# A change to a kernel

A Trainium2 kernel in raw Bass. Each change is traced through the code before it is run; then its result is given, and at the end why.

## The inputs

From the reference program:

~~~python
D_MODEL = 1024
BATCH = 1
SEQ = 512
DEPTH = 2
D_MIX = D_MODEL
GROUP = D_MIX // 4
HEAD_DIM = 64
N_HEADS = GROUP // HEAD_DIM
D_IN = 10 * GROUP
CONV_WIDTH = 31
RET_CHUNK = 128
RET_ROT_THETA = 10000.0
MOBA_BLOCK = 256
MOBA_TOPK = 3
MOBA_QCHUNK = 64
ROPE_THETA = 500000.0
ROT_DIM = HEAD_DIM // 4
POOL_WINDOWS = (2, 4, 8, 16)
POOL_GROUP = GROUP // len(POOL_WINDOWS)
D_FF = -(-8 * D_MODEL // (3 * 256)) * 256
NEG = -1e30
kernel_name = "hybrid_parallel_conv_ret_moba_pool"
_drawn_inputs = setup_inputs
def setup_inputs(seed: int = 0) -> dict:
    key = jax.random.key(seed)
    ks = jax.random.split(key, 24)
    f32 = jnp.float32
    nrm = lambda k, shp, sc: jax.random.normal(k, shp, f32) * sc
    L = DEPTH
    return {
        "x": nrm(ks[0], (BATCH, SEQ, D_MODEL), 1.0),
        "attn_pre_g": 1.0 + nrm(ks[1], (L, D_MODEL), 0.05),
        "w_in": nrm(ks[2], (L, D_MODEL, D_IN), D_MODEL ** -0.5),
        "conv_w": nrm(ks[3], (L, CONV_WIDTH, GROUP), CONV_WIDTH ** -0.5),
        "conv_b": nrm(ks[4], (L, GROUP), 0.02),
        "conv_ln_g": 1.0 + nrm(ks[5], (L, GROUP), 0.05),
        "conv_ln_b": nrm(ks[6], (L, GROUP), 0.02),
        "ret_gn_g": 1.0 + nrm(ks[7], (L, GROUP), 0.05),
        "ret_gn_b": nrm(ks[8], (L, GROUP), 0.02),
        "pool_w": nrm(ks[9], (L, len(POOL_WINDOWS), POOL_GROUP, POOL_GROUP), POOL_GROUP ** -0.5),
        "pool_b": nrm(ks[10], (L, GROUP), 0.02),
        "pool_scale": 1.0 + nrm(ks[11], (L, GROUP), 0.1),
        "w_out": nrm(ks[12], (L, D_MIX, D_MODEL), D_MIX ** -0.5),
        "attn_post_g": 1.0 + nrm(ks[13], (L, D_MODEL), 0.05),
        "ffn_pre_g": 1.0 + nrm(ks[14], (L, D_MODEL), 0.05),
        "w_gate": nrm(ks[15], (L, D_MODEL, D_FF), D_MODEL ** -0.5),
        "w_up": nrm(ks[16], (L, D_MODEL, D_FF), D_MODEL ** -0.5),
        "w_down": nrm(ks[17], (L, D_FF, D_MODEL), D_FF ** -0.5),
        "ffn_post_g": 1.0 + nrm(ks[18], (L, D_MODEL), 0.05),
    }
def setup_inputs(seed=0):
    import zlib
    import numpy as np
    out = dict(_drawn_inputs(seed))
    spreads = {}
    factors = {'conv_ln_b': 4.734, 'ret_gn_b': 5.349, 'pool_b': 2.938}
    for name, (base, spread) in spreads.items():
        noise = np.random.default_rng([zlib.crc32(name.encode()), seed]).standard_normal(out[name].shape)
        drawn = base * np.exp(spread * noise) if base else spread * noise
        out[name] = __import__('jax').numpy.asarray(drawn.astype(out[name].dtype))
    for name, factor in factors.items():
        out[name] = (out[name] * factor).astype(out[name].dtype)
    return out
~~~

## The kernel

This version passes the check below. Parts that the changes do not touch are left out, as marked.

~~~python
import math
from contextlib import ExitStack
import concourse.bass as bass
from concourse import mybir
F32 = mybir.dt.float32
F16 = mybir.dt.float16
BF16 = mybir.dt.bfloat16
I32 = mybir.dt.int32
ALU = mybir.AluOpType
ACT = mybir.ActivationFunctionType
AX_X = mybir.AxisListType.X
P = 128
DM = 1024
S = 512
L = 2
KT = DM // P
HALF = S // 2
NT = S // P
G = DM // 4
HD = 64
NH = G // HD
CW = 31
# ... lines 23 to 26 left out
PARTS = 4
# ... lines 28 to 30 left out
W_SCALE = 1024.0
A_SCALE = 32.0
UNSCALE = 1.0 / (W_SCALE * A_SCALE)
# ... lines 34 to 43 stand in the diff
DN0 = GU0 + N_GU
SLOTS = DN0 + N_DN
# ... lines 46 to 60 left out
FIRST_OF = {slot: min(UNIT_AT[slot, t] for t in TILES) for slot in range(SLOTS)}
# ... lines 62 to 68 stand in the diff
TICKS = 0
for slot, tiles in UNITS:
    TICK0.append(TICKS)
    TICKS += 2 * KT if slot < OUT0 or GU0 <= slot < DN0 else 4
# ... lines 73 to 106 stand in the diff
                   ("lng", 2), ("lnb", 2), ("gng", 2), ("gnb", 2), ("pb", 2), ("ps", 2)):
    PAR[name] = PAR_COLS
# ... lines 109 to 116 stand in the diff
    PARX_COLS += cols
CST = {}
# ... lines 119 to 125 left out
def trunk_program(nc, x, weights, params, gains, pool_w, consts, out):
    with ExitStack() as ctx:
        def sb(name, shape, dt=F32):
            return ctx.enter_context(nc.sbuf_tensor(name, shape, dt))
# ... lines 130 to 133 left out
        R = sb("R", [P, 2048])
# ... lines 135 to 140 stand in the diff
        E = sb("E", [P, 4672])
        cst = sb("cst", [P, CST_COLS])
# ... lines 143 to 149 stand in the diff
            at = CST[name]
# ... lines 151 to 153 left out
        ident16, neg16 = C("ident16").bitcast(BF16), C("neg16").bitcast(BF16)
        fT = U[:, :].bitcast(F16).rearrange("p (h f t) -> p h f t", h=2, f=FT)
        def carve(buf, sizes):
            at, got = 0, []
            for n in sizes:
                got.append(buf[:, at:at + n])
                at += n
            return got
# ... lines 162 to 164 left out
        ubuf = ubuf_w.rearrange("p (c t) -> p c t", c=2)
        rv = rv_w.rearrange("p (t c) -> p t c", t=NT)
        mv = mv_w.rearrange("p (t c) -> p t c", t=NT)
        mqk = mqk_w.rearrange("p (q t c) -> p q t c", q=2, t=2)
        mkT = mkT_w.rearrange("p (c t) -> p c t", c=2)
        mqT = mqT_w.rearrange("p (b c t) -> p b c t", b=2, c=2)
        osb = o_w.rearrange("p (t c) -> p t c", t=2)
        th = th_w.rearrange("p (c t) -> p c t", c=2)
        qk_w, rT_w, sm_w = carve(R, [2 * 2 * G, 4 * P, 4 * P])
# ... lines 174 to 180 stand in the diff
        t2 = t2_w.rearrange("p (c t) -> p c t", c=2)
# ... lines 182 to 186 left out
        rz = rz_w.rearrange("p (c t) -> p c t", c=2)
        cn = cn_w.rearrange("p (t c) -> p t c", t=2)
        ybuf = yb_w.rearrange("p (c t) -> p c t", c=2)
# ... lines 190 to 193 left out
        fbuf = R[:, 2 * S:4 * S].rearrange("p (b t) -> p b t", b=2)
# ... lines 195 to 201 stand in the diff
            return slice(P * tiles[0], P * (tiles[-1] + 1))
        def tok(t):
            return slice(P * t, P * (t + 1))
        def b256(b):
            return bank[b][:, :].rearrange("p (c t) -> p c t", c=2)
        def b128(b):
            return bank[b][:, :].rearrange("p (c t) -> p c t", c=4)
        def par_col(l, name, c):
            return par[:, l, PAR[name] + c:PAR[name] + c + 1]
        def px(l, name, c):
            return parx[:, l, PARX[name] + c:PARX[name] + c + 1]
# ... lines 213 to 225 left out
        setup_done = sem("setup_done")
        y_sq = sem("y_sq")
        x_upd = sem("x_upd")
        x_sq = sem("x_sq")
        xn_sb = sem("xn_sb")
        hT_ps = sem("hT_ps")
# ... lines 232 to 234 left out
        hb_sb = sem("hb_sb")
# ... lines 236 to 245 left out
        retN_sb = sem("retN_sb")
        retY_ps = sem("retY_ps")
        ret_z = sem("ret_z")
        rg_th = sem("rg_th")
        ret_g = sem("ret_g")
        ret_y32 = sem("ret_y32")
        ret_hi = sem("ret_hi")
        ret_y = sem("ret_y")
        conv_sb = sem("conv_sb")
        convT_ps = sem("convT_ps")
        conv_rs = sem("conv_rs")
        convN_sb = sem("convN_sb")
# ... lines 258 to 260 left out
        conv_y32 = sem("conv_y32")
        conv_hi = sem("conv_hi")
        conv_y = sem("conv_y")
        pool_u = sem("pool_u")
# ... lines 265 to 267 left out
        pool_hi = sem("pool_hi")
        pool_y = sem("pool_y")
# ... lines 270 to 272 left out
        mv_sb = sem("mv_sb")
        mT_ps = sem("mT_ps")
        mkT_sb = sem("mkT_sb")
        mS_ps = sem("mS_ps")
        mM = sem("mM")
        mP = sem("mP")
        mPT_ps = sem("mPT_ps")
        mPT_sb = sem("mPT_sb")
        mPV = sem("mPV")
        mO_sb = sem("mO_sb")
        mY_ps = sem("mY_ps")
        moba_hi = sem("moba_hi")
        moba_y = sem("moba_y")
# ... lines 286 to 299 left out
        def hs(l, s):
            return 2 * l + s + 1
        def ts(l, t):
            return NT * l + t + 1
        def ths(l, t, h):
            return NH * (NT * l + t) + h + 1
        def fno(l, f, t):
            return len(HIDDEN) * l + HIDDEN_AT[(f, t)] + 1
        def unit_bank(slot, s):
            return UNIT_AT[(slot, 2 * s)] % 4
# ... lines 310 to 315 left out
        def yno(kind, l, t):
            return NT * (2 * l + (kind == "fpost")) + t
        def xno(kind, l, t):
            return NT * (2 * l + (kind == "fpre")) + t
# ... lines 320 to 323 left out
        def _(sp):
# ... lines 325 to 330 left out
            for n in range(PARTS * L * SLOTS):
# ... lines 332 to 341 left out
                if n == 3 * PARTS - 1:
                    sp.dma_start(cst[:, P:], consts[:, P:]).then_inc(consts_in, 16)
                    sp.wait_ge(dve_tick, 1)
                    for i in range(L):
# ... lines 346 to 356 stand in the diff
                    gain_load(2, l)
                    if l + 1 < L:
                        sp.wait_ge(xn_sb, xno("fpre", l, NT - 1) + 1)
                        gain_load(1, l + 1)
            for t in range(NT):
# ... lines 362 to 368 stand in the diff
            for l in range(L):
                for name, source, cols, scale in PARX_FROM:
# ... lines 371 to 376 stand in the diff
                nc.gpsimd.tensor_tensor(pbs, pbs, par[:, l, PAR["ps"]:PAR["ps"] + 2],
                                        ALU.mult).then_inc(setup_done, 1)
        @block.tensor
        def _(pe):
            mm = nc.tensor.matmul
            freed_by = [None] * 8
            def take(b, sem, value):
                if freed_by[b] is not None:
                    pe.wait_ge(*freed_by[b])
                freed_by[b] = (sem, value)
# ... lines 387 to 393 left out
            def last_read(l, slot, s):
                if slot >= GU0:
                    return f_sb, fno(l, slot - GU0, 2 * s)
# ... lines 397 to 403 stand in the diff
                if FIRST_OF[slot] == i:
                    pe.wait_ge(lo_split, PARTS * (l * SLOTS + slot + 1))
# ... lines 406 to 408 left out
                pre = {0: "pre", GU0: "fpre"}.get(slot)
# ... lines 410 to 424 left out
                elif wide:
# ... lines 426 to 429 left out
                    for c in range(2):
                        for k in range(KT):
                            between(KT * c + k)
                            cols = slice(P * c, P * (c + 1))
                            last = split3(dst[c], [w[0][:, k, cols], w[1][:, k, cols]],
                                          [hT[:, 0, k, span(tiles)], hT[:, 1, k, span(tiles)]],
                                          k == 0, k == KT - 1, True)
# ... lines 437 to 448 stand in the diff
                        for m in range(2):
# ... lines 450 to 463 left out
            def rows_of(h):
                return slice(HD * (h % 2), HD * (h % 2) + HD)
# ... lines 466 to 528 left out
            def moba_T(l, t):
                pe.wait_ge(mrot, hs(l, t // 2))
                take(4, mkT_sb, ts(l, t))
                for q in range(2):
# ... lines 533 to 549 stand in the diff
                for j in range(t + 1):
                    last = transpose(b128(5)[:, j, :], pr[:, h % 2, tok(j)])
                last.then_inc(mPT_ps, 1)
# ... lines 553 to 565 left out
            def moba_stage(l, s, k):
                def th_of(g, i):
                    return 2 * s + g // 2, 2 * (g % 2) + i
                if 1 <= k <= 4:
# ... lines 570 to 576 stand in the diff
# ... lines 577 to 608 left out
        def _(act):
# ... lines 610 to 614 left out
                act.wait_ge(unit_done, tile_no(l, OUT0 + N_OUT - 1 if kind == "post" else SLOTS - 1, t))
# ... lines 616 to 626 left out
            def h_hi_of(kind, l, t):
                act.wait_ge(hT_ps, xno(kind, l, t) + 1)
                copy(hT[:, 0, :, tok(t)], pair(t).rearrange("p (k t) -> p k t", k=KT),
                     A_SCALE / RN).then_inc(h_hi, 1)
# ... lines 631 to 649 stand in the diff
            def conv_scale(l, s):
                act.wait_ge(conv_rs, hs(l, s))
# ... lines 652 to 658 stand in the diff
                    o = osb[:, i // NH, HD * (i % NH):HD * (i % NH + 1)]
                    affine(o, o, rsy[:, i:i + 1], nmr[:, i:i + 1]).then_inc(retN_sb, 1)
            def ret_affine(l, s):
                act.wait_ge(retY_ps, hs(l, s))
                if hs(l, s) > 1:
                    act.wait_ge(ret_y, hs(l, s) - 1)
                for c in range(2):
# ... lines 666 to 685 stand in the diff
            def from_unit(l, slot, s, dst, done):
                act.wait_ge(unit_done, unit_no(l, slot, s))
                copy(dst, b256(unit_bank(slot, s)), UNSCALE).then_inc(done, 1)
            def ret_T_copy(l, t):
                act.wait_ge(retT_ps, ts(l, t))
                if l or t:
                    act.wait_ge(retO_ps, ts(l, t) - 1)
                copy(rT, b128(4)).then_inc(retT_sb, 1)
# ... lines 694 to 698 left out
            def moba_in(l, s, q):
                slot, done = ((MQ, mq_sb), (MK, mk_sb))[q]
                act.wait_ge(unit_done, unit_no(l, slot, s))
                if l or s:
                    act.wait_ge(mT_ps, ts(l, 2 * s) - 1)
                copy(mqk[:, q, :, :], b256(unit_bank(slot, s)),
                     UNSCALE * (HD ** -0.5 if q == 0 else 1.0)).then_inc(done, 1)
            def m_T_copy(l, t):
                act.wait_ge(mT_ps, ts(l, t))
                if ts(l, t) > 2:
                    act.wait_ge(mS_ps, ths(l, t, 3) - 2 * NH)
                if l:
                    act.wait_ge(mS_ps, ths(l - 1, NT - 1, NH - 1))
                copy(mqT[:, t % 2, :, :], b128(4)[:, 0:2, :]).then_inc(mqT_sb, 1)
                copy(mkT[:, :, tok(t)], b128(4)[:, 2:4, :]).then_inc(mkT_sb, 1)
# ... lines 714 to 730 left out
            def m_stage(l, s, k):
                def th_of(g, i):
                    return 2 * s + g // 2, 2 * (g % 2) + i
                if 1 <= k <= 4:
                    m_PT_copy(l, *th_of(k - 1, 0))
                if k <= 3:
                    m_exp(l, *th_of(k, 0))
                    m_exp(l, *th_of(k, 1))
                if 1 <= k <= 4:
                    m_PT_copy(l, *th_of(k - 1, 1))
# ... lines 741 to 782 left out
            for l in range(L):
                z = l * SLOTS
                if l:
# ... lines 786 to 790 left out
                    h_hi_of("pre", l, 3)
# ... lines 792 to 860 stand in the diff
                square_y("post", l, 1)
# ... lines 862 to 889 left out
        def _(dve):
            V = nc.vector
            ticks = [0]
            def tick(ins):
                ins.then_inc(dve_tick, 1)
                ticks[0] += 1
                return ticks[0]
            def after(n=None):
                dve.wait_ge(dve_tick, ticks[0] if n is None else n)
            def rsqrt(cols, fill=None):
# ... lines 900 to 902 left out
                for step, c in enumerate((-3.0, -12.0, -768.0)):
# ... lines 904 to 920 left out
                    ins = V.scalar_tensor_tensor(out=yy, in0=tt, scalar=c, in1=yy, op0=ALU.add, op1=ALU.mult)
# ... lines 922 to 962 left out
            def norm_x(kind, l, t):
                n = xno(kind, l, t)
                r = rstd(4 + t, (x_sq, n + 1))
                if t == 0:
# ... lines 967 to 972 stand in the diff
                dve.wait_ge(h_hi, xno(kind, l, t) + 1)
# ... lines 974 to 976 left out
            def lo_of(src, ready, kt, l, s, scale, done):
                dve.wait_ge(ready, hs(l, s))
                V.scalar_tensor_tensor(out=ycat[:, 1, kt:kt + 2, half(s)], in0=src, scalar=scale,
                                       in1=ycat[:, 0, kt:kt + 2, half(s)], op0=ALU.mult,
                                       op1=ALU.subtract).then_inc(done, 1)
            def glu(l, s):
                dve.wait_ge(unit_done, unit_no(l, CONV_A, s))
                dve.wait_ge(glu_th, hs(l, s))
                at = CW - 1 + HALF * s
                V.scalar_tensor_tensor(out=hbuf[:, :, at:at + HALF], in0=th, scalar=1.0,
                                       in1=b256(unit_bank(CONV_A, s)), op0=ALU.add,
                                       op1=ALU.mult).then_inc(hb_sb, 1)
            tap_tick = [0, 0]
            taps_done = {}
            def conv(l, s, n):
                if (l, s) not in taps_done:
                    taps_done[(l, s)] = 0
# ... lines 994 to 1003 stand in the diff
                        after(tap_tick[c])
                        ins = V.scalar_tensor_tensor(out=cacc[:, c, :], in0=src, scalar=w,
# ... lines 1006 to 1008 left out
                    else:
# ... lines 1010 to 1019 stand in the diff
                    tick(V.bn_stats(cst_st[:, 6 * t:6 * t + 6], b256(5)[:, t, :]))
                after()
                for t in range(2):
# ... lines 1023 to 1036 stand in the diff
                dve.wait_ge(conv_z, 2 * hs(l, s))
                V.scalar_tensor_tensor(out=ybuf, in0=th, scalar=1.0, in1=ybuf, op0=ALU.add,
                                       op1=ALU.mult).then_inc(conv_y32, 1)
# ... lines 1040 to 1063 left out
                scratch_read[:] = [(rot_done, 2 * hs(l, s) - 1 + q)]
# ... lines 1065 to 1070 stand in the diff
                    ins = rotate(u, u, table("mc", s, 8), table("ms", s, 8), 2 * NH, 8)
                    if q == 0:
                        scratch_read[:] = [(dve_tick, tick(ins))]
                    else:
                        ins.then_inc(mrot, 1)
                        scratch_read[:] = [(mrot, hs(l, s))]
            def ret_mask(l, t):
                dve.wait_ge(retS_ps, ts(l, t))
                if l or t:
                    dve.wait_ge(retO_ps, ts(l, t) - 1)
                smv = sm.rearrange("p (c two) t -> p two c t", two=2)
                for e, b in ((0, 6), (1, 4)):
                    V.tensor_tensor(smv[:, e, :, :], b128(b)[:, 0:2, :],
                                    tri.unsqueeze(1).to_broadcast([P, 2, P]), ALU.mult).then_inc(retS_sb, 1)
            def ret_state(l, t):
# ... lines 1086 to 1090 left out
                for i in range(2):
                    r = slice(HD * i, HD * i + HD)
                    ins = V.tensor_tensor(state[r, :, r], state[r, :, r], b128(6)[r, 0:2, r], ALU.add)
# ... lines 1094 to 1097 left out
            def ret_norm(l, s, fill=None):
# ... lines 1099 to 1110 left out
# ... lines 1111 to 1126 stand in the diff
# ... lines 1127 to 1129 left out
                at = 16 + HALF * s
# ... lines 1131 to 1147 left out
                for i, (r, c, v) in enumerate(sums_):
                    ins = V.scalar_tensor_tensor(out=pooled[r, c, :], in0=v, scalar=1.0 / WINDOWS[i],
# ... lines 1150 to 1154 left out
            def m_max(l, t, h):
                i = ths(l, t, h)
                dve.wait_ge(mS_ps, i)
                if i > 8:
                    dve.wait_ge(mP, i - 8)
                c = (i - 1) % 8
                V.tensor_reduce(nms[:, c:c + 1], bank[(4, 6)[h % 2]][:, 0:P * (t + 1)], AX_X, ALU.max,
                                negate=True).then_inc(mM, 1)
# ... lines 1163 to 1211 left out
            for l in range(L):
# ... lines 1213 to 1221 left out
                else:
# ... lines 1223 to 1310 stand in the diff
                norm_y("post", l, 1)
# ... lines 1312 to 1374 left out
def kernel(x, attn_pre_g, w_in, conv_w, conv_b, conv_ln_g, conv_ln_b, ret_gn_g, ret_gn_b, pool_w, pool_b,
# ... lines 1376 to 1380 left out
    weights = np.empty((L, SLOTS, P, SLOT), np.float32)
# ... lines 1382 to 1388 stand in the diff
    weights[:, GU0:DN0] = gu.transpose(0, 3, 2, 1, 4, 5).reshape(L, N_GU, P, SLOT)
# ... lines 1390 to 1410 left out
~~~

## The check

Each version is built for the chip and then run in the instruction-level simulator with its race detector on. The run must end, and the outputs must be finite and agree with the reference within bounds. A version can fail by a data race, a semaphore race, a deadlock, NaN or inf, wrong values, a read of memory that it has not written, or a refusal by the build. The simulator fills memory that was never written with NaN and refuses most reads of bytes that still belong to an earlier tile.

## Change 1, to the kernel above

~~~diff
--- before.py
+++ after.py
@@ -34,10 +34,10 @@
 RSQRT_MAGIC = float(0x5F3759DF)
 RS = -8192.0
 RN = -1024.0 / 27.0
-CONV_A, CONV_G, RQ, RK, RV, POOL, MQ, MK, MV, RG = range(10)
+CONV_A, CONV_G, MQ, MK, MV, RQ, RK, RV, POOL, RG = range(10)
 BLOCK_OF = {CONV_A: 0, CONV_G: 1, RQ: 2, RK: 3, RV: 4, POOL: 9, MQ: 6, MK: 7, MV: 8, RG: 5}
 TOKEN_MAJOR = (RQ, RK, RV, MQ, MK, MV)
-IN_GROUPS = (range(0, 6), range(6, 10))
+IN_GROUPS = (range(0, 4), range(4, 8), range(8, 10))
 N_IN, N_OUT, N_GU, N_DN = 10, 4, FT, FT // 2
 OUT0 = N_IN
 GU0 = OUT0 + N_OUT
@@ -62,7 +62,6 @@
 LAST_OF = {slot: max(UNIT_AT[slot, t] for t in TILES) for slot in range(SLOTS)}
 HIDDEN = [(slot - GU0, tiles) for slot, tiles in UNITS if GU0 <= slot < DN0]
 HIDDEN_AT = {(f, t): i for i, (f, tiles) in enumerate(HIDDEN) for t in tiles}
-GU_EARLY = 2
 PAIR = (0, 2, 6, 4)
 assert len(UNIT_AT) == NT * SLOTS
 TICK0 = []
@@ -73,34 +72,22 @@
 OUT_TICK = TICK0[FIRST_OF[OUT0]]
 GU_TICK = TICK0[FIRST_OF[GU0]]
 DN_TICK = TICK0[UNIT_AT[DN0 + N_DN - DN_TAIL, 0]]
-AT = [
-    {
-        ("pre_T", 2): 20, ("pre_T", 3): 46, ("ret_T", 0): 86, ("ret_S", 0): 92, ("ret_T", 1): 100,
-        ("ret_O", 0): 112, ("ret_S", 1): 119, ("ret_O", 1): 133, ("ret_Y", 0): 156, ("ret_T", 2): 175,
-        ("ret_S", 2): 180, ("ret_O", 2): 190, ("ret_T", 3): 191, ("ret_S", 3): 196, ("ret_O", 3): 205,
-        ("conv_T", 0): 208, ("conv_Y", 0): 236, ("pool_Y", 0): 246, ("moba_T", 0): 255, ("moba_T", 1): 257,
-        ("moba_stage", 0): 260, ("moba_stage", 1): 267, ("moba_stage", 2): 283, ("moba_stage", 3): 285,
-        ("moba_stage", 4): 291, ("moba_T", 2): 293, ("moba_stage", 5): 295, ("moba_Y", 0): 304,
-        ("moba_T", 3): 312, ("moba_stage", 6): 316, ("moba_stage", 7): 322, ("ret_Y", 1): 326,
-        ("conv_T", 1): 328, ("moba_stage", 8): 336, ("moba_stage", 9): 337, ("conv_Y", 1): 340,
-        ("pool_Y", 1): 341, ("moba_stage", 10): 342, ("moba_stage", 11): 343, ("moba_Y", 1): 344,
-        ("fpre_T", 0): 362, ("fpre_T", 1): 374, ("fpre_T", 2): 387, ("fpre_T", 3): 422, ("pre_T", 0): 944,
-        ("pre_T", 1): 956,
-    },
-    {
-        ("pre_T", 2): 11, ("pre_T", 3): 28, ("ret_T", 0): 83, ("ret_S", 0): 89, ("ret_O", 0): 106,
-        ("ret_T", 1): 107, ("ret_S", 1): 129, ("ret_O", 1): 133, ("ret_Y", 0): 156, ("ret_T", 2): 174,
-        ("ret_S", 2): 181, ("ret_O", 2): 185, ("ret_T", 3): 186, ("ret_S", 3): 196, ("ret_O", 3): 204,
-        ("conv_T", 0): 213, ("conv_Y", 0): 235, ("moba_T", 0): 256, ("pool_Y", 0): 257, ("moba_T", 1): 260,
-        ("moba_stage", 0): 262, ("moba_stage", 1): 271, ("moba_stage", 2): 282, ("moba_stage", 3): 285,
-        ("moba_stage", 4): 289, ("moba_stage", 5): 290, ("moba_T", 2): 292, ("moba_Y", 0): 298,
-        ("moba_T", 3): 300, ("moba_stage", 6): 305, ("moba_stage", 7): 318, ("ret_Y", 1): 322,
-        ("conv_T", 1): 327, ("moba_stage", 8): 340, ("moba_stage", 9): 341, ("conv_Y", 1): 342,
-        ("pool_Y", 1): 343, ("moba_stage", 10): 344, ("moba_stage", 11): 345, ("moba_Y", 1): 346,
-        ("fpre_T", 0): 359, ("fpre_T", 1): 368, ("fpre_T", 2): 388, ("fpre_T", 3): 417, ("pre_T", 0): 946,
-        ("pre_T", 1): 958,
-    },
-]
+AT0 = {
+    ("pre_T", 2): 8, ("pre_T", 3): 36,
+    ("moba_T", 0): 84, ("moba_T", 1): 87, ("moba_stage", 0): 92, ("moba_stage", 1): 100,
+    ("moba_T", 2): 140, ("moba_stage", 2): 150, ("moba_stage", 3): 158, ("moba_T", 3): 160,
+    ("moba_stage", 4): 166, ("moba_stage", 5): 174, ("moba_Y", 0): 182,
+    ("moba_stage", 6): 186, ("conv_T", 0): 188, ("moba_stage", 7): 194, ("ret_T", 0): 196, ("ret_S", 0): 200,
+    ("conv_Y", 0): 204, ("ret_O", 0): 206, ("ret_T", 1): 209, ("moba_stage", 8): 212, ("ret_S", 1): 216,
+    ("ret_O", 1): 221, ("moba_stage", 9): 224, ("moba_stage", 10): 232, ("moba_stage", 11): 242,
+    ("moba_Y", 1): 250, ("ret_Y", 0): 256, ("ret_T", 2): 262, ("ret_S", 2): 266, ("ret_O", 2): 272,
+    ("ret_T", 3): 275, ("ret_S", 3): 280, ("ret_O", 3): 286, ("pool_Y", 0): 290, ("conv_T", 1): 296,
+    ("conv_Y", 1): 314, ("ret_Y", 1): 318, ("pool_Y", 1): 330,
+    ("fpre_T", 0): OUT_TICK + 40, ("fpre_T", 1): OUT_TICK + 60,
+    ("fpre_T", 2): GU_TICK + 8, ("fpre_T", 3): GU_TICK + 40,
+    ("pre_T", 0): DN_TICK + 16 + 20, ("pre_T", 1): DN_TICK + 32 + 20,
+}
+AT = [dict(AT0) for _ in range(L)]
 PAR = {}
 PAR_COLS = 0
 for name, cols in (("cw", 2 * CW), ("cb", 2),
@@ -109,8 +96,7 @@
     PAR_COLS += cols
 PARX = {}
 PARX_COLS = 0
-PARX_FROM = (("cw", "cw", 2 * CW, 0.5 * UNSCALE),
-             ("lng", "lng", 2, 1.0 / RS), ("lng_half", "lng", 2, 0.5 / RS), ("lnb_half", "lnb", 2, 0.5),
+PARX_FROM = (("lng", "lng", 2, 1.0 / RS), ("lng_half", "lng", 2, 0.5 / RS), ("lnb_half", "lnb", 2, 0.5),
              ("gng", "gng", 2, 1.0 / RS), ("pbs", "pb", 2, 1.0))
 for name, _, cols, _ in PARX_FROM:
     PARX[name] = PARX_COLS
@@ -135,6 +121,7 @@
         Z = sb("Z", [P, 2 * (HALF + 14) + 2 * (HALF + 12) + HALF + 8 + 2 * HALF])
         gbc = sb("gbc", [P, 2, DM])
         sink = sb("sink", [P, DM], BF16)
+        gt = sb("gt", [P, 2, HALF])[:, :, :]
         raw = sb("raw", [P, NRAW, RAW])
         ring = sb("ring", [P, RING, 2, SLOT], F16)
         U = sb("U", [P, FT * S])
@@ -143,7 +130,7 @@
         par = sb("par", [P, L, PAR_COLS])
         parx = sb("parx", [P, L, PARX_COLS])
         bd = sb("bd", [P, L, 2, P])
-        small = sb("small", [P, 164])
+        small = sb("small", [P, 172])
         ps = ctx.enter_context(nc.psum_tensor("ps", [P, 8 * 512], F32))
         bank = [ps[:, 512 * i:512 * (i + 1)] for i in range(8)]
         def C(name):
@@ -174,7 +161,7 @@
         qk = qk_w.rearrange("p (q t c) -> p q t c", q=2, t=2)
         rT = rT_w.rearrange("p (c t) -> p c t", c=4)
         sm = sm_w.rearrange("p (h t) -> p h t", h=4)
-        pr_w, pT_w = carve(R, [2 * S, 2 * S])
+        pr_w, pT_w = gbc[:, 0, :], gbc[:, 1, :]
         pr = pr_w.rearrange("p (b t) -> p b t", b=2)
         pT = pT_w.rearrange("p (b j t) -> p b j t", b=2, j=NT)
         t2_w, t4_w, t8, pooled_w = carve(Z, [2 * (HALF + 14), 2 * (HALF + 12), HALF + 8, 2 * HALF])
@@ -195,7 +182,7 @@
         m_at = 6 * HALF
         xn = [E[:, m_at:m_at + DM], E[:, 4672 - 4 - DM:4672 - 4]]
         (rsx, rst, rsy, nmr, nms, sums, rinv, bst, mvr, cst_st, cmv, ssq, nv, ny, nh) = carve(
-            small, [8, 8, 8, 8, 8, 8, 8, 48, 16, 12, 4, 8, 8, 8, 4])
+            small, [10, 10, 10, 10, 8, 8, 8, 48, 16, 12, 4, 8, 8, 8, 4])
         def half(s):
             return slice(HALF * s, HALF * (s + 1))
         def span(tiles):
@@ -346,11 +333,10 @@
                         for g in range(4):
                             r = slice(HD * (g % 2), HD * (g % 2) + HD)
                             sp.dma_start(bd[r, i, g // 2, r], pool_w[i, g, :, :]).then_inc(maps_in, 16)
-                if at == PARTS * (OUT0 + 4) - 1:
-                    if l:
-                        sp.wait_ge(x_upd, yno("fpost", l - 1, NT - 1) + 1)
+                if at == PARTS * (GU0 + 3) - 1:
+                    sp.wait_ge(mPT_ps, ths(l, NT - 1, NH - 1))
                     gain_load(0, l)
-                    sp.wait_ge(xn_sb, xno("pre", l, NT - 1) + 1)
+                    sp.wait_ge(mPV, ths(l, NT - 1, NH - 1))
                     gain_load(3, l)
                 if at == PARTS * (GU0 + 20) - 1:
                     sp.wait_ge(x_upd, yno("post", l, NT - 1) + 1)
@@ -362,7 +348,7 @@
                 sp.wait_ge(x_upd, yno("fpost", L - 1, t) + 1)
                 sp.dma_start(out[tok(t), :], xs[:, t, :]).then_inc(stored, 16)
             sp.wait_ge(stored, 16 * NT)
-        SCALED = L * len(PARX_FROM)
+        SCALED = L * (len(PARX_FROM) + 1)
         @block.gpsimd
         def _(pool):
             pool.wait_ge(params_in, 16)
@@ -371,6 +357,9 @@
                     nc.gpsimd.tensor_scalar(parx[:, l, PARX[name]:PARX[name] + cols],
                                             par[:, l, PAR[source]:PAR[source] + cols], scale, 1.0, ALU.mult,
                                             ALU.mult).then_inc(setup_done, 1)
+            for l in range(L):
+                cw = par[:, l, PAR["cw"]:PAR["cw"] + 2 * CW]
+                nc.gpsimd.tensor_scalar(cw, cw, 0.5 * UNSCALE, 1.0, ALU.mult, ALU.mult).then_inc(setup_done, 1)
             pool.wait_ge(setup_done, SCALED)
             for l in range(L):
                 pbs = parx[:, l, PARX["pbs"]:PARX["pbs"] + 2]
@@ -397,7 +386,7 @@
                 return {CONV_A: (hb_sb, hs(l, s)), CONV_G: (glu_th, hs(l, s)), RQ: (rot_done, 2 * hs(l, s) - 1),
                         RK: (rot_done, 2 * hs(l, s)), RV: (rv_sb, hs(l, s)), POOL: (pool_u, hs(l, s)),
                         MQ: (mq_sb, hs(l, s)), MK: (mk_sb, hs(l, s)), MV: (mv_sb, hs(l, s)),
-                        RG: (ret_y32, hs(l, s))}[slot]
+                        RG: (ret_g, hs(l, s))}[slot]
             def unit(l, i, between):
                 slot, tiles = UNITS[i]
                 s, t = tiles[0] // 2, tiles[0]
@@ -437,12 +426,12 @@
                 else:
                     kind, n = ("post", slot - OUT0) if slot < GU0 else ("fpost", slot - DN0)
                     if kind == "post" and t % 2 == 0:
-                        pe.wait_ge((pool_y, conv_y, ret_y, moba_y)[n], hs(l, s))
+                        pe.wait_ge((moba_y, conv_y, ret_y, pool_y)[n], hs(l, s))
                     if n == 0:
                         for b in (PAIR[t], PAIR[t] + 1):
                             take(b, x_upd, yno(kind, l, t) + 1)
                     for c in range(2):
-                        k = (2 * n + c - 2) % KT if kind == "post" else 2 * n + c
+                        k = (4, 0, 2, 6)[n] + c if kind == "post" else 2 * n + c
                         src = ycat if kind == "post" else fT
                         if kind == "fpost" and t in (0, 2):
                             pe.wait_ge(f_lo, fno(l, k, t))
@@ -533,17 +522,19 @@
                     for c in range(2):
                         last = transpose(b128(4)[:, 2 * q + c, :], mqk[:, q, t % 2, P * c:P * (c + 1)])
                 last.then_inc(mT_ps, 1)
-            def moba_S(l, t, h):
-                if h == 0:
+            def moba_S(l, t, h0):
+                if h0 == 0:
                     pe.wait_ge(consts_in, 16)
                     pe.wait_ge(mqT_sb, ts(l, t))
                     pe.wait_ge(mkT_sb, ts(l, t))
-                b, r = (4, 6)[h % 2], rows_of(h)
-                take(b, mP, ths(l, t, h))
-                q = mqT[r, t % 2, h // 2, :]
-                mm(bank[b][:, tok(t)], ident16, neg16, start=True, stop=True)
-                mm(bank[b][:, 0:P * (t + 1)], q, mkT[r, h // 2, 0:P * (t + 1)], start=False, stop=True,
-                   skip_group_check=True).then_inc(mS_ps, 1)
+                for h in (h0, h0 + 1):
+                    b = (4, 6)[h % 2]
+                    take(b, mP, ths(l, t, h))
+                    mm(bank[b][:, tok(t)], ident16, neg16, start=True, stop=True)
+                for h in (h0, h0 + 1):
+                    b, r = (4, 6)[h % 2], rows_of(h)
+                    mm(bank[b][:, 0:P * (t + 1)], mqT[r, t % 2, h // 2, :], mkT[r, h // 2, 0:P * (t + 1)], start=False,
+                       stop=True, skip_group_check=True).then_inc(mS_ps, 1)
             def moba_PT(l, t, h):
                 pe.wait_ge(mP, ths(l, t, h))
                 take(5, mPT_sb, ths(l, t, h))
@@ -570,7 +561,6 @@
                     moba_PT(l, *th_of(k - 1, 0))
                 if k <= 3:
                     moba_S(l, *th_of(k, 0))
-                    moba_S(l, *th_of(k, 1))
                 if k >= 2:
                     moba_O(l, *th_of(k - 2, 0))
                     moba_O(l, *th_of(k - 2, 1))
@@ -631,19 +621,22 @@
             def hi_of(src, ready, kt, l, s, scale, done):
                 act.wait_ge(ready, hs(l, s) * (2 if ready is pool_y32 else 1))
                 copy(ycat[:, 0, kt:kt + 2, half(s)], src, scale).then_inc(done, 1)
+            th_read, ybuf_read = [], []
+            def th_free(reader):
+                for sem_, value in th_read:
+                    act.wait_ge(sem_, value)
+                th_read[:] = [reader]
+            def ybuf_free(reader):
+                for sem_, value in ybuf_read:
+                    act.wait_ge(sem_, value)
+                ybuf_read[:] = [reader]
             def glu_tanh(l, s):
                 act.wait_ge(unit_done, unit_no(l, CONV_G, s))
-                if l or s:
-                    act.wait_ge(hb_sb, hs(l, s) - 1)
-                if l and s == 0:
-                    act.wait_ge(conv_y32, 2 * l)
+                th_free((hb_sb, hs(l, s)))
                 A(th, b256(unit_bank(CONV_G, s)), ACT.Tanh, scale=0.5 * UNSCALE).then_inc(glu_th, 1)
             def rg_tanh(l, s):
                 act.wait_ge(unit_done, unit_no(l, RG, s))
-                act.wait_ge(hb_sb, hs(l, 1))
-                act.wait_ge(conv_y32, hs(l, 0))
-                if s:
-                    act.wait_ge(ret_g, hs(l, 0))
+                th_free((ret_g, hs(l, s)))
                 A(th, b256(unit_bank(RG, s)), ACT.Tanh, scale=0.5 * UNSCALE).then_inc(rg_th, 1)
             def affine(dst, src, scale, bias):
                 return A(dst, src, ACT.Identity, scale=scale, bias=bias)
@@ -652,7 +645,7 @@
                 if hs(l, s) > 1:
                     act.wait_ge(convY_ps, hs(l, s) - 1)
                 for t in range(2):
-                    affine(cn[:, t, :], b256(5)[:, t, :], rsy[:, t:t + 1], nmr[:, t:t + 1]).then_inc(convN_sb, 1)
+                    affine(cn[:, t, :], b256(5)[:, t, :], rsy[:, 8 + t:9 + t], nmr[:, 8 + t:9 + t]).then_inc(convN_sb, 1)
             def ret_scale(l, s):
                 act.wait_ge(ret_rs, hs(l, s))
                 for i in range(8):
@@ -666,20 +659,17 @@
                     affine(rz[:, c, :], b256(5)[:, c, :], px(l, "gng", c), par_col(l, "gnb", c)).then_inc(ret_z, 1)
             def pool_affine(l, s):
                 act.wait_ge(poolY_ps, hs(l, s))
-                act.wait_ge(conv_y, hs(l, s))
+                ybuf_free((pool_y, hs(l, s)))
                 for c in range(2):
                     affine(ybuf[:, c, :], b256(6)[:, c, :], par_col(l, "ps", c),
                            px(l, "pbs", c)).then_inc(pool_y32, 1)
             def conv_affine(l, s):
                 act.wait_ge(convY_ps, hs(l, s))
-                act.wait_ge(hb_sb, hs(l, 1))
-                if s:
-                    act.wait_ge(ret_g, hs(l, 1))
-                if l or s:
-                    act.wait_ge(pool_y, hs(l, s) - 1)
+                th_free((conv_y32, hs(l, s)))
                 for c in range(2):
                     A(th[:, c, :], b256(5)[:, c, :], ACT.Tanh, scale=px(l, "lng_half", c),
                       bias=px(l, "lnb_half", c)).then_inc(conv_th, 1)
+                ybuf_free((conv_y, hs(l, s)))
                 for c in range(2):
                     affine(ybuf[:, c, :], b256(5)[:, c, :], px(l, "lng", c),
                            par_col(l, "lnb", c)).then_inc(conv_z, 1)
@@ -792,69 +782,71 @@
                 else:
                     glu_tanh(l, 0)
                     split_hi(4)
-                split_hi(z + 5, z + 6, z + 7)
+                split_hi(z + 5)
+                moba_in(l, 0, 0)
+                split_hi(z + 6)
+                moba_in(l, 0, 1)
+                split_hi(z + 7)
+                m_T_copy(l, 0)
+                m_T_copy(l, 1)
+                glu_tanh(l, 1)
+                m_stage(l, 0, 0)
+                split_hi(z + 8)
+                m_stage(l, 0, 1)
+                split_hi(z + 9)
+                moba_in(l, 1, 0)
+                split_hi(z + 10)
+                moba_in(l, 1, 1)
+                split_hi(z + 11)
+                m_T_copy(l, 2)
+                from_unit(l, MV, 0, mv[:, 0:2, :], mv_sb)
+                m_stage(l, 0, 2)
+                m_stage(l, 0, 3)
+                m_T_copy(l, 3)
+                m_stage(l, 0, 4)
+                hi_of(b256(5), mY_ps, 4, l, 0, A_SCALE, moba_hi)
+                m_stage(l, 1, 0)
+                conv_scale(l, 0)
                 from_unit(l, RV, 0, rv[:, 0:2, :], rv_sb)
+                m_stage(l, 1, 1)
                 ret_T_copy(l, 0)
-                split_hi(z + 8)
+                conv_affine(l, 0)
+                from_unit(l, MV, 1, mv[:, 2:4, :], mv_sb)
+                hi_of(ybuf, conv_y32, 0, l, 0, 0.5 * A_SCALE, conv_hi)
                 ret_O_copy(l, 0)
                 ret_T_copy(l, 1)
-                split_hi(z + 9)
+                m_stage(l, 1, 2)
+                split_hi(z + 12)
                 ret_O_copy(l, 1)
-                from_unit(l, POOL, 0, ubuf[:, :, 16:16 + HALF], pool_u)
+                m_stage(l, 1, 3)
+                split_hi(z + 13)
+                m_stage(l, 1, 4)
                 ret_scale(l, 0)
-                glu_tanh(l, 1)
-                split_hi(z + 10)
-                ret_T_copy(l, 2)
+                hi_of(b256(5), mY_ps, 4, l, 1, A_SCALE, moba_hi)
+                split_hi(z + 14)
                 ret_affine(l, 0)
                 from_unit(l, RV, 1, rv[:, 2:4, :], rv_sb)
-                split_hi(z + 11)
+                ret_T_copy(l, 2)
+                split_hi(z + 15)
+                from_unit(l, POOL, 0, ubuf[:, :, 16:16 + HALF], pool_u)
                 ret_O_copy(l, 2)
-                from_unit(l, POOL, 1, ubuf[:, :, 16 + HALF:16 + S], pool_u)
                 ret_T_copy(l, 3)
-                split_hi(z + 12)
                 ret_O_copy(l, 3)
-                split_hi(z + 13)
-                conv_scale(l, 0)
-                conv_affine(l, 0)
-                hi_of(ybuf, conv_y32, 0, l, 0, 0.5 * A_SCALE, conv_hi)
-                moba_in(l, 0, 0)
-                moba_in(l, 0, 1)
+                rg_tanh(l, 0)
                 pool_affine(l, 0)
                 hi_of(ybuf, pool_y32, 6, l, 0, A_SCALE, pool_hi)
-                m_T_copy(l, 0)
-                m_T_copy(l, 1)
-                from_unit(l, MV, 0, mv[:, 0:2, :], mv_sb)
-                m_stage(l, 0, 0)
-                rg_tanh(l, 0)
-                m_stage(l, 0, 1)
-                moba_in(l, 1, 0)
                 hi_of(rz, ret_y32, 2, l, 0, 0.5 * A_SCALE * UNSCALE, ret_hi)
-                m_stage(l, 0, 2)
-                split_hi(z + 14)
-                m_stage(l, 0, 3)
-                moba_in(l, 1, 1)
-                m_stage(l, 0, 4)
-                split_hi(z + 15)
-                m_T_copy(l, 2)
-                m_T_copy(l, 3)
-                from_unit(l, MV, 1, mv[:, 2:4, :], mv_sb)
-                hi_of(b256(5), mY_ps, 4, l, 0, A_SCALE, moba_hi)
+                from_unit(l, POOL, 1, ubuf[:, :, 16 + HALF:16 + S], pool_u)
+                conv_scale(l, 1)
                 ret_scale(l, 1)
-                m_stage(l, 1, 0)
-                m_stage(l, 1, 1)
                 split_hi(z + 16)
-                ret_affine(l, 1)
-                rg_tanh(l, 1)
-                hi_of(rz, ret_y32, 2, l, 1, 0.5 * A_SCALE * UNSCALE, ret_hi)
-                conv_scale(l, 1)
-                m_stage(l, 1, 2)
-                m_stage(l, 1, 3)
                 conv_affine(l, 1)
                 hi_of(ybuf, conv_y32, 0, l, 1, 0.5 * A_SCALE, conv_hi)
-                m_stage(l, 1, 4)
+                rg_tanh(l, 1)
+                ret_affine(l, 1)
+                hi_of(rz, ret_y32, 2, l, 1, 0.5 * A_SCALE * UNSCALE, ret_hi)
                 pool_affine(l, 1)
                 hi_of(ybuf, pool_y32, 6, l, 1, A_SCALE, pool_hi)
-                hi_of(b256(5), mY_ps, 4, l, 1, A_SCALE, moba_hi)
                 split_hi(z + 17)
                 square_y("post", l, 0)
                 square_x("fpre", l, 0)
@@ -967,6 +959,9 @@
                     dve.wait_ge(gain_in[1], 16 * (2 * l + (1 if kind == "pre" else 2)))
                 if n > 1:
                     dve.wait_ge(hT_ps, n - 1)
+                if kind == "fpre" and t == 1:
+                    dve.wait_ge(convT_ps, hs(l, 1))
+                    dve.wait_ge(mY_ps, hs(l, 1))
                 V.scalar_tensor_tensor(out=xn[t % 2], in0=xs[:, t, :], scalar=r, in1=gbc[:, 1, :], op0=ALU.mult,
                                        op1=ALU.mult).then_inc(xn_sb, 1)
             def h_lo_of(kind, l, t):
@@ -994,10 +989,12 @@
                     dve.wait_ge(hb_sb, hs(l, s))
                     if hs(l, s) > 1:
                         dve.wait_ge(convT_ps, hs(l, s) - 1)
+                    if s == 0:
+                        dve.wait_ge(hT_ps, xno("pre", l, NT - 1) + 1)
                 for i in range(taps_done[(l, s)], min(taps_done[(l, s)] + n, 2 * CW)):
                     k, c = i // 2, i % 2
                     src = hbuf[:, c, HALF * s + k:HALF * s + k + HALF]
-                    w = px(l, "cw", 2 * k + c)
+                    w = par_col(l, "cw", 2 * k + c)
                     if k == 0:
                         ins = V.tensor_scalar(cacc[:, c, :], src, w, par_col(l, "cb", c), ALU.mult, ALU.add)
                     else:
@@ -1010,10 +1007,8 @@
                         tap_tick[c] = tick(ins)
                     taps_done[(l, s)] = i + 1
             def norm_rows_free(l, s, ret):
-                if not ret:
-                    dve.wait_ge(retN_sb, 8 * hs(l, s))
-                elif l or s:
-                    dve.wait_ge(convN_sb, 2 * hs(l, s) - 2)
+                if l or s:
+                    dve.wait_ge(*((retN_sb, 8 * hs(l, s) - 8) if ret else (convN_sb, 2 * hs(l, s) - 2)))
             def conv_norm(l, s, fill=None):
                 dve.wait_ge(convT_ps, hs(l, s))
                 for t in range(2):
@@ -1023,14 +1018,14 @@
                     tick(V.bn_aggr(cmv[:, 2 * t:2 * t + 2], cst_st[:, 6 * t:6 * t + 6]))
                 after()
                 norm_rows_free(l, s, 0)
-                tick(V.tensor_scalar(rsx[:, 0:2], cmv.rearrange("p (t v) -> p t v", v=2)[:, :, 1], 1e-5, None,
+                tick(V.tensor_scalar(rsx[:, 8:10], cmv.rearrange("p (t v) -> p t v", v=2)[:, :, 1], 1e-5, None,
                                      ALU.add))
-                n = tick(rsqrt(slice(0, 2), fill))
+                n = tick(rsqrt(slice(8, 10), fill))
                 if fill:
                     fill()
                 after(n)
-                V.scalar_tensor_tensor(out=nmr[:, 0:2], in0=cmv.rearrange("p (t v) -> p t v", v=2)[:, :, 0],
-                                       scalar=-1.0, in1=rsy[:, 0:2], op0=ALU.mult,
+                V.scalar_tensor_tensor(out=nmr[:, 8:10], in0=cmv.rearrange("p (t v) -> p t v", v=2)[:, :, 0],
+                                       scalar=-1.0, in1=rsy[:, 8:10], op0=ALU.mult,
                                        op1=ALU.mult).then_inc(conv_rs, 1)
             def conv_out(l, s):
                 dve.wait_ge(conv_th, 2 * hs(l, s))
@@ -1065,6 +1060,8 @@
             def moba_rotate(l, s):
                 dve.wait_ge(mq_sb, hs(l, s))
                 dve.wait_ge(mk_sb, hs(l, s))
+                if s == 0:
+                    dve.wait_ge(hT_ps, xno("pre", l, NT - 2) + 1)
                 for q in range(2):
                     u = mqk[:, q, :, :].rearrange("p t (a d) -> p (t a) d", d=HD)[:, :, 0:16].rearrange(
                         "p a (h d) -> p a h d", h=2)
@@ -1111,16 +1108,19 @@
                 if fill:
                     fill()
                 after(n)
-                V.scalar_tensor_tensor(out=nmr, in0=mvr.rearrange("p (i v) -> p i v", v=2)[:, :, 0],
+                V.scalar_tensor_tensor(out=nmr[:, 0:8], in0=mvr.rearrange("p (i v) -> p i v", v=2)[:, :, 0],
                                        scalar=-1.0, in1=rsy[:, 0:8], op0=ALU.mult,
                                        op1=ALU.mult).then_inc(ret_rs, 1)
+            def gate(l, s):
+                dve.wait_ge(rg_th, hs(l, s))
+                if hs(l, s) > 1:
+                    dve.wait_ge(ret_y32, hs(l, s) - 1)
+                V.scalar_tensor_tensor(out=gt, in0=th, scalar=1.0, in1=b256(unit_bank(RG, s)), op0=ALU.add,
+                                       op1=ALU.mult).then_inc(ret_g, 1)
             def ret_out(l, s):
-                dve.wait_ge(rg_th, hs(l, s))
+                dve.wait_ge(ret_g, hs(l, s))
                 dve.wait_ge(ret_z, 2 * hs(l, s))
-                V.scalar_tensor_tensor(out=rz, in0=th, scalar=1.0, in1=rz, op0=ALU.add,
-                                       op1=ALU.mult).then_inc(ret_g, 1)
-                dve.wait_ge(ret_g, hs(l, s))
-                V.tensor_tensor(rz, rz, b256(unit_bank(RG, s)), ALU.mult).then_inc(ret_y32, 1)
+                V.tensor_tensor(rz, rz, gt, ALU.mult).then_inc(ret_y32, 1)
             def pool_windows(l, s):
                 dve.wait_ge(pool_u, hs(l, s))
                 if hs(l, s) > 1:
@@ -1223,88 +1223,90 @@
                     glu(l, 0)
                     split_lo(4)
                     dve.wait_ge(consts_in, 16)
-                ret_rotate(l, 0, 0)
-                split_lo(z + 5, z + 6)
-                ret_rotate(l, 0, 1)
-                split_lo(z + 7)
+                split_lo(z + 5)
                 dve.wait_ge(unit_done, unit_no(l, CONV_A, 0))
                 tick(V.memset(state, 0.0))
                 zeroed[0] = tick(V.memset(ubuf[:, :, 0:16], 0.0))
-                conv(l, 0, 5)
+                conv(l, 0, 6)
+                split_lo(z + 6)
+                conv(l, 0, 6)
+                moba_rotate(l, 0)
+                split_lo(z + 7)
+                conv(l, 0, 8)
+                m_max(l, 0, 0)
+                m_max(l, 0, 1)
+                split_lo(z + 8)
+                glu(l, 1)
+                conv(l, 0, 4)
+                m_max(l, 0, 2)
+                m_max(l, 0, 3)
+                split_lo(z + 9)
+                conv(l, 0, 10)
+                split_lo(z + 10)
+                conv(l, 0, 8)
+                moba_rotate(l, 1)
+                split_lo(z + 11)
+                conv(l, 0, 10)
+                m_max(l, 1, 0)
+                m_max(l, 1, 1)
+                conv(l, 0, 6)
+                m_max(l, 1, 2)
+                m_max(l, 1, 3)
+                m_norm(l, 0)
+                ret_rotate(l, 0, 0)
+                conv(l, 0, 2 * CW)
+                m_norm(l, 1)
+                ret_rotate(l, 0, 1)
+                lo_of(b256(5), moba_hi, 4, l, 0, A_SCALE, moba_y)
+                m_max(l, 2, 0)
+                m_max(l, 2, 1)
+                conv_norm(l, 0, lambda: conv(l, 1, 1))
+                conv(l, 1, 4)
+                m_max(l, 2, 2)
+                m_max(l, 2, 3)
+                conv(l, 1, 4)
                 ret_mask(l, 0)
-                conv(l, 0, 7)
-                split_lo(z + 8)
-                ret_state(l, 0)
-                ret_mask(l, 1)
-                conv(l, 0, 8)
-                split_lo(z + 9)
-                ret_state(l, 1)
-                ret_norm(l, 0, lambda: conv(l, 0, 1))
-                conv(l, 0, 10)
-                glu(l, 1)
-                split_lo(z + 10)
-                ret_rotate(l, 1, 0)
-                conv(l, 0, 8)
-                ret_rotate(l, 1, 1)
-                split_lo(z + 11)
-                ret_mask(l, 2)
-                conv(l, 0, 10)
-                ret_state(l, 2)
-                conv(l, 0, 4)
-                split_lo(z + 12)
-                ret_mask(l, 3)
-                conv(l, 0, 2 * CW)
-                split_lo(z + 13)
-                conv_norm(l, 0, lambda: conv(l, 1, 1))
-                pool_windows(l, 0)
                 conv_out(l, 0)
                 lo_of(ybuf, conv_hi, 0, l, 0, 0.5 * A_SCALE, conv_y)
-                moba_rotate(l, 0)
-                conv(l, 1, 2)
-                lo_of(ybuf, pool_hi, 6, l, 0, A_SCALE, pool_y)
-                conv(l, 1, 6)
-                m_max(l, 0, 0)
-                m_max(l, 0, 1)
-                conv(l, 1, 14)
-                m_max(l, 0, 2)
-                m_max(l, 0, 3)
-                conv(l, 1, 3)
-                ret_out(l, 0)
-                m_max(l, 1, 0)
-                m_max(l, 1, 1)
-                lo_of(rz, ret_hi, 2, l, 0, 0.5 * A_SCALE * UNSCALE, ret_y)
-                split_lo(z + 14)
-                conv(l, 1, 4)
-                m_max(l, 1, 2)
-                m_norm(l, 0)
-                m_max(l, 1, 3)
-                moba_rotate(l, 1)
-                conv(l, 1, 8)
-                split_lo(z + 15)
-                m_norm(l, 1)
-                ret_norm(l, 1, lambda: conv(l, 1, 1))
-                lo_of(b256(5), moba_hi, 4, l, 0, A_SCALE, moba_y)
-                conv(l, 1, 2)
-                m_max(l, 2, 0)
-                m_max(l, 2, 1)
-                conv(l, 1, 2 * CW)
-                m_max(l, 2, 2)
-                m_max(l, 2, 3)
-                ret_out(l, 1)
-                lo_of(rz, ret_hi, 2, l, 1, 0.5 * A_SCALE * UNSCALE, ret_y)
-                conv_norm(l, 1)
-                split_lo(z + 16)
-                pool_windows(l, 1)
+                ret_state(l, 0)
                 m_max(l, 3, 0)
                 m_max(l, 3, 1)
+                split_lo(z + 12)
+                ret_mask(l, 1)
+                ret_state(l, 1)
                 m_max(l, 3, 2)
                 m_max(l, 3, 3)
                 m_norm(l, 2)
+                split_lo(z + 13)
+                ret_rotate(l, 1, 0)
+                ret_norm(l, 0, lambda: conv(l, 1, 1))
+                ret_rotate(l, 1, 1)
+                split_lo(z + 14)
+                m_norm(l, 3)
+                lo_of(b256(5), moba_hi, 4, l, 1, A_SCALE, moba_y)
+                conv(l, 1, 14)
+                split_lo(z + 15)
+                ret_mask(l, 2)
+                conv(l, 1, 4)
+                ret_state(l, 2)
+                pool_windows(l, 0)
+                ret_mask(l, 3)
+                conv(l, 1, 6)
+                gate(l, 0)
+                ret_out(l, 0)
+                conv(l, 1, 2 * CW)
+                lo_of(rz, ret_hi, 2, l, 0, 0.5 * A_SCALE * UNSCALE, ret_y)
+                lo_of(ybuf, pool_hi, 6, l, 0, A_SCALE, pool_y)
+                conv_norm(l, 1)
+                ret_norm(l, 1)
+                pool_windows(l, 1)
+                split_lo(z + 16)
                 conv_out(l, 1)
                 lo_of(ybuf, conv_hi, 0, l, 1, 0.5 * A_SCALE, conv_y)
+                gate(l, 1)
+                ret_out(l, 1)
+                lo_of(rz, ret_hi, 2, l, 1, 0.5 * A_SCALE * UNSCALE, ret_y)
                 lo_of(ybuf, pool_hi, 6, l, 1, A_SCALE, pool_y)
-                m_norm(l, 3)
-                lo_of(b256(5), moba_hi, 4, l, 1, A_SCALE, moba_y)
                 split_lo(z + 17)
                 norm_y("post", l, 0)
                 norm_x("fpre", l, 0)
@@ -1382,7 +1384,7 @@
     by_col = w_in.reshape(L, KT, P, N_IN, G)
     for slot, blk in BLOCK_OF.items():
         weights[:, slot] = by_col[:, :, :, blk].transpose(0, 2, 1, 3).reshape(L, P, SLOT)
-    out_k = [(k - 2) % KT for k in range(KT)]
+    out_k = [k + c for k in (4, 0, 2, 6) for c in range(2)]
     weights[:, OUT0:GU0] = w_out.reshape(L, KT, P, DM)[:, out_k].reshape(L, N_OUT, 2, P, DM).transpose(
         0, 1, 3, 2, 4).reshape(L, N_OUT, P, SLOT)
     gu = np.stack([w_gate.reshape(L, KT, P, FT, P), w_up.reshape(L, KT, P, FT, P)], axis=4)
~~~

### Trace

1. The diff, hunk by hunk.
- Slots are renumbered: MQ, MK, MV become 2, 3, 4; RQ, RK, RV, POOL become 5 to 8. `IN_GROUPS` has three groups.
- `GU_EARLY` goes.
- One `AT0` replaces two tick tables, so the PE order changes.
- `parx` loses "cw"; GpSimd scales `par`'s cw in place; `SCALED` is raised to match.
- `gt` (2 KiB per partition) is new; `small` goes 164 to 172.
- `pr` and `pT` move from R to `gbc[:, 0]` and `gbc[:, 1]`.
- The first four `small` pieces grow to 10.
- Gain loads 0 and 3 wait on `mPT_ps` and `mPV`.
- RG's bank is freed by `ret_g`; OUT order is moba, conv, ret, pool, with the host permutation changed.
- `moba_S` handles a head pair.
- ACT: `th_free` and `ybuf_free` replace explicit waits; the issue list is rewritten.
- DVE: waits are added in `norm_x`, `conv` and `moba_rotate`; conv statistics use columns 8:10; `gate` is new; the issue list is rewritten.

2. Sizes. `small`: 4·10 + 3·8 = 64, +48 = 112, +16 = 128, +12 = 140, +4 = 144, +3·8 = 168, +4 = 172. It agrees. `pr_w` and `pT_w` needed 2·S = 1024 columns each; `gbc[:, i, :]` has DM = 1024. Growth is 2048 + 32 bytes, minus 2·62·4 = 496 for `parx`, about 1.5 KiB; the total cannot be formed from the printed lines.

3. OUT permutation. Device: `k = (4, 0, 2, 6)[n] + c`, waits `(moba_y, conv_y, ret_y, pool_y)[n]`. The writers use ycat at kt 4 (moba), 0 (conv), 2 (ret), 6 (pool). Host: `out_k` = 4,5,0,1,2,3,6,7. All three agree.

4. Could a gain load overwrite `pr` or `pT` too soon? `gain_load(0, l)` waits for the last `mPT_ps`, the transposes that read `pr`. `gain_load(3, l)` waits for the last `mPV`, the reader of `pT`. The removed wait on the previous layer's `x_upd` is covered through the chain: mPT needs mP, mP needs mM, and mM comes from DVE after the earlier `norm_y` in its queue. That closes through the semaphore chain.

5. `th` and `ybuf`. On ACT the writers of `th` run glu 0, glu 1, conv 0, rg 0, conv 1, rg 1, each waiting on the preceding reader: hb_sb 1, hb_sb 2, conv_y32 1, ret_g 1, conv_y32 2; layer 1 begins on ret_g 2. `ybuf` alternates conv_y and pool_y. `gate` writes `gt` only after `ret_y32` of the previous half, and reads the RG bank before `ret_g` frees it. DVE may read that PSUM operand, since the other input is SBUF. No hole here.

6. `moba_S` pairs. Stage k = 1 takes bank 4 on mP of head 0 and bank 6 on mP of head 1, both from stage 0. ACT's `m_exp(0,0)`, `m_exp(0,1)` precede and need stage 0's `mS_ps`, through `mM`. Both masks use `start=True` in different banks, and the second matmuls add where the bits are set, as the Trainium skill's PSUM page describes. Sound.

7. Now the queue orders, since three of them were rewritten. With 16 ticks per input unit, PE has MV 0 at 128 to 144, RK 0 to 176, RV 0 to 192, MV 1 to 208. First half: moba stages 0 to 5 at 92, 100, 150, 158, 166, 174, then `moba_Y` 0 at 182. DVE has `m_norm(l, 0)`, `ret_rotate(l, 0, 0)`, conv, `m_norm(l, 1)`, `ret_rotate(l, 0, 1)`, then `lo_of(... moba_y)`. ACT has `m_stage(l, 0, 4)` then `hi_of(b256(5), mY_ps, 4, l, 0 ...)`. No split stands between the second `m_norm` and what it depends on, so `moba_Y` 0 is reached.

8. Middle. PE: m6 186, conv_T 0 188, m7 194, ret_T 0, ret_S 0, conv_Y 0, ret_O 0, ret_T 1, m8 212, ret_S 1, ret_O 1 221, m9 224. ACT: m_stage(1,0), conv_scale, RV, m_stage(1,1), ret_T_copy 0, conv_affine 0, and so on. DVE: m_max(2,0..1), conv_norm, m_max(2,2..3), ret_mask 0, conv_out, ret_state 0, m_max(3,0..1), `split_lo(z + 12)`. ACT's `split_hi(z + 12)` follows `m_stage(l, 1, 2)`, which needs m_max(3,0) and (3,1), both before that split on DVE. No cycle. The same test for slot 13: `split_hi(z + 13)` follows `m_stage(l, 1, 3)`, which needs m_max(3,2), (3,3), ahead of `split_lo(z + 13)`. Clean. The output banks of `ret_O` and `moba_O` are left out, so ret_O 1 between m8 and m9 cannot be judged on that score.

9. Slot 14, the same test. ACT: `m_stage(l, 1, 4)`, `ret_scale(l, 0)`, `hi_of(b256(5), mY_ps, 4, l, 1, A_SCALE, moba_hi)`, `split_hi(z + 14)`. DVE: `split_lo(z + 14)`, `m_norm(l, 3)`, `lo_of(b256(5), moba_hi, 4, l, 1, ...)`. Does anything ACT needs before its split lie behind DVE's split?
- `hi_of` begins with `act.wait_ge(ready, hs(l, s) * ...)`: mY_ps at hs(0, 1) = 2.
- `mY_ps` 2 comes from PE's `moba_Y` 1 (tick 250), which projects or transposes the normalised output of tiles 2 and 3. The semaphore `mO_sb` marks that output as stored, and `m_norm(l, 3)` is the only issue for tile 3.
- `m_norm(l, 3)` stands on DVE behind `split_lo(z + 14)`.
- `split_lo(z + 14)` makes the fp16 remainder of slot 14, which needs the high part that ACT writes in `split_hi(z + 14)`.
- `split_hi(z + 14)` stands on ACT behind that `hi_of`.
The ScalarE and VectorE queues are strict FIFO by the Trainium skill's TensorE page, so nothing overtakes.

10. Can an edge of that ring be absent? The bodies of `split_hi`, `split_lo`, `m_norm` and `moba_Y` are left out. The names and the two-term `ring[..., 2, ...]` layout leave the remainder dependent on the high part. In the old lists every `split_lo(n)` could follow its `split_hi(n)`: ACT had `hi_of(... moba_hi)` for half 1 then `split_hi(z + 17)`, and DVE had `m_norm(l, 3)`, `lo_of`, then `split_lo(z + 17)`, with `m_norm` before the split. The new DVE list reverses that relation for slot 14. Layer 0 meets it first, with z = 0, on every schedule.

11. The remaining places, briefly. `conv` waits for `hT_ps` of tile 3 and `moba_rotate` for tile 2 before touching areas shared with `xn`; `norm_x` for fpre tile 1 waits on `convT_ps` and `mY_ps`. Conv's statistics in columns 8:10 no longer meet ret's 0:8. How the left-out lines of `ret_norm` slice `rsx` is not shown. SP at slot GU0+3 waits on the last `mPT_ps`, which moba reaches with weights already issued, so no separate cycle arises there.

12. Weighing. The ring in step 9, ACT `hi_of` → PE `moba_Y` 1 → DVE `m_norm(l, 3)` → DVE `split_lo(14)` → ACT `split_hi(14)` → ACT `hi_of`, is certain if the left-out bodies hold the dependences their names carry. The bank question in step 8 would, if it bites, also end in a stall. The forecast is a deadlock in layer 0, before any output is stored.

Verdict before the run: it deadlocks (chance of passing: 5 in 100).

### Result

The version deadlocked.

~~~text
DeadlockException: Deadlock detected!
simulate(): machine quiescent with 10 timeline(s) still parked — deadlock:
  Core 0: DVE waits for ACT, ACT waits for PE, PE waits for DVE.
  Core 0: DVE is stuck at I-10303 (TensorScalarPtr, kernel.py:924): hi_split (Sem110) is 56 and must be >= 57. ACT I-8310 (Activation, kernel.py:602) would add 1, but comes 2 instructions after I-8307, where ACT is stuck; 319 more instructions would add to it.
  Core 0: ACT is stuck at I-8307 (Activation, kernel.py:602): mY_ps (Sem172) is 1 and must be >= 2. PE I-1965 (Matmult, kernel.py:382) would add 1, but comes 4 instructions after I-1961, where PE is stuck; 2 more instructions would add to it.
  Core 0: PE is stuck at I-1961 (EventSemaphore, just before kernel.py:382): mO_sb (Sem171) is 3 and must be >= 4. DVE I-10315 (TensorTensor, kernel.py:1171) would add 1, but comes 7 instructions after I-10303, where DVE is stuck; 4 more instructions would add to it.
  Core 0: SP is stuck at I-186 (DMACopy, kernel.py:324): lo_split (Sem111) is 56 and must be >= 57. DVE I-10303 (TensorScalarPtr, kernel.py:924) would add 1, but DVE is stuck at it; 319 more instructions would add to it.
  Co
~~~

## Trying a fix

Step 9 found it. DVE holds at `hi_split` 56 for 57, the first part of slot 14 (4·14 + 1); ACT holds at `mY_ps` 1 for 2; PE holds at `mO_sb` 3 for 4. The repair must put `m_norm(l, 3)` ahead of `split_lo(z + 14)` on DVE.

~~~diff
--- before.py
+++ after.py
@@ -1282,7 +1282,7 @@
                 ret_norm(l, 0, lambda: conv(l, 1, 1))
                 ret_rotate(l, 1, 1)
-                split_lo(z + 14)
                 m_norm(l, 3)
                 lo_of(b256(5), moba_hi, 4, l, 1, A_SCALE, moba_y)
+                split_lo(z + 14)
                 conv(l, 1, 14)
                 split_lo(z + 15)
~~~

With `m_norm(l, 3)` issued first, `moba_Y` 1 can finish, ACT can pass `hi_of` and then write the high part of slot 14, which DVE takes up last. No count or size changes. The later printed lists, followed through slots 15, 16 and 17, show no second ring. The risk is a race or a wait in left-out lines, among the areas shared in E and `gbc`, that the stall hid. Chance of passing: 72 in 100.

The patched version passed the check.

The run confirms that the stall is gone and that no second fault stops the check; the patched version was not run on a chip. The patch cures the fault. Slot 14's low part now waits behind `m_norm(l, 3)` and its `lo_of`. "The repair must put" is too strong: moving ScalarE's `split_hi(z + 14)` ahead of `hi_of` would likely also break the ring, which was not run.

## Why change 1 failed

The rule: a wait must not stand ahead, on one engine's queue, of the instruction that lets its increment happen. The Trainium skill's TensorE page supplies the strict FIFO for ScalarE and VectorE. Before the change, `m_norm(l, 3)` preceded `split_lo(z + 17)`, the split paired with ScalarE's after `hi_of`.

A chip would hang too: TensorE's matmuls stay in program order (only weight loads are pulled ahead), and the skill's hang page lists unsatisfiable semaphore waits as a cause. Not run.

The trace in hindsight. The forecast was right. Step 9 decided it; step 10 asked whether an edge could be missing. Step 1 is wrong that `SCALED` is raised: `PARX_FROM` goes from six entries to five and the expression adds one, so the value stays L · 6 = 12, which fits the two in-place multiplies, one per layer, that replace the "cw" entry. This has no part in the stall.

Step 10 rested on the left-out bodies of `split_hi`, `split_lo`, `m_norm` and `moba_Y`; the message confirms the waits on `hi_split`, `mY_ps` and `mO_sb`. Step 7's ticks rested on the left-out building of `UNITS`, and step 11's remark on SP on left-out ring waits.

Step 8's doubt about the output banks is settled for `ret_O` 1: it has tick 221, TensorE was stuck later, ahead of `moba_Y` 1 at tick 250, and the patched version keeps that order and passes.

To carry over. When a change rewrites the issue lists of several in-order engines, pair each producer and consumer, such as `split_hi(n)` with `split_lo(n)`, and check that nothing the producer's queue waits for earlier is issued behind the consumer's wait.
